# A change to a kernel

A Trainium2 kernel in raw Bass. Each change is traced through the code before it is run; then its result is given, and at the end why.

## The inputs

From the reference program:

~~~python
D_MODEL = 1024
BATCH = 1
SEQ = 1024
DEPTH = 2
DEC_BATCH = 8
DEC_SEQ = 8
PAST_LEN = 2048
PAGE_SIZE = 128
N_A = DEPTH // 2
N_B = DEPTH - N_A
D_RNN = D_MODEL
N_LRU_BLOCKS = 4
LRU_BW = D_RNN // N_LRU_BLOCKS
CONV_W = 4
C_GATE = 8.0
N_HEADS = 16
N_KV_HEADS = 4
HEAD_DIM = 64
GROUP = N_HEADS // N_KV_HEADS
WINDOW = 128
ATTN_BLOCK = WINDOW
N_BUCKETS = 32
MAX_DISTANCE = 128
D_FF = 3 * D_MODEL
FFN_CONV_W = 3
EPS = 1e-6
NEG_INF = -1e30
kernel_name = "yoco_rglru_swa_sink_convffn_step"
~~~

The reference program's inputs, by name, type and shape:

~~~text
x_prompt: float32 [1, 1024, 1024]
x_sample: float32 [8, 8, 1024]
state_lru_h: float32 [1, 8, 1024]
state_lru_conv: float32 [1, 8, 3, 1024]
state_ffn_conv: float32 [2, 8, 2, 3072]
cache_k_win: float32 [8, 128, 4, 64]
cache_v_win: float32 [8, 128, 4, 64]
a_norm: float32 [1, 1024]
a_w_in: float32 [1, 1024, 2048]
a_conv_w: float32 [1, 4, 1024]
a_conv_b: float32 [1, 1024]
a_gate_r_w: float32 [1, 4, 256, 256]
a_gate_r_b: float32 [1, 1024]
a_gate_i_w: float32 [1, 4, 256, 256]
a_gate_i_b: float32 [1, 1024]
a_lambda: float32 [1, 1024]
a_w_out: float32 [1, 1024, 1024]
kv_norm: float32 [1024]
w_kv: float32 [1024, 512]
b_kv: float32 [512]
k_norm: float32 [64]
b_norm: float32 [1, 1024]
w_q: float32 [1, 1024, 1024]
b_q: float32 [1, 1024]
q_norm: float32 [1, 64]
sinks: float32 [1, 16]
w_o: float32 [1, 1024, 1024]
b_o: float32 [1, 1024]
rel_bias: float32 [32, 16]
f_norm: float32 [2, 1024]
f_w_up: float32 [2, 1024, 6144]
f_conv_w: float32 [2, 3, 3072]
f_conv_b: float32 [2, 3072]
f_w_down: float32 [2, 3072, 1024]
~~~

## The kernel

This version passes the check below. Parts that the changes do not touch are left out, as marked.

~~~python
from contextlib import ExitStack
import numpy as np
import concourse.bass as bass
from concourse import mybir
P = 128
F32 = mybir.dt.float32
F32R = mybir.dt.float32r
ACT = mybir.ActivationFunctionType
ALU = mybir.AluOpType
AX_X = mybir.AxisListType.X
ds = bass.ds
D = 1024
SEQ = 1024
DEC_B = 8
DEC_T = 8
NS = DEC_B * DEC_T
T = SEQ + NS
KD = D // P
# ... lines 19 to 21 left out
FT = D_FF // P
FFN_W = 3
HEADS = 16
KV_HEADS = 4
HD = 64
WIN = 128
# ... lines 28 to 35 left out
FB = 6
# ... lines 37 to 46 left out
HT = T // 2
# ... lines 48 to 53 left out
KB = WIN + 1
# ... lines 55 to 60 left out
NFROW = 40
F_W, F_B, F_S = 0, 3, 4
class Tally:
    def __init__(self, eng, sem):
        self.eng, self.sem, self.at = eng, sem, 0
    def mark(self, ins):
        ins.then_inc(self.sem, 1)
        self.at = self.at + 1
    def settle(self):
        self.eng.wait_ge(self.sem, self.at)
# ... lines 71 to 73 left out
def build(nc, A):
    with ExitStack() as ctx:
        def sem(name):
            return ctx.enter_context(nc.semaphore(name))
        base = (nc.sbuf_base + 63) // 64 * 64
        top = [base]
        def at(name, shape, dt, offset):
            return nc.alloc_sbuf_tensor_at(name, shape, dt, offset=offset)
# ... lines 82 to 94 left out
        reg_w = top[0]
# ... lines 96 to 98 left out
        convin = take("convin", [P, 1120], F32)
# ... lines 100 to 107 left out
        fcol = take("fcol", [P, FT, NFROW], F32)
# ... lines 109 to 141 left out
        bias = at("bias", [P, HEADS, 2 * WIN], F32, reg_x)
# ... lines 143 to 162 left out
        rawu = [at("rawu0", [P, 2, 2, 4, P], F32, reg_w), at("rawu1", [P, 2, 2, 4, P], F32, reg_x + 4 * row)]
        slot_a = at("slot_a", [P, 2, 4, P], F32R, reg_w + 2 * KD * P * 4)
        slot_c = at("slot_c", [P, 2, 4, P], F32R, reg_w + 3 * KD * P * 4)
        slot_b = at("slot_b", [P, 2, 4, P], F32R, reg_w + 4 * KD * P * 4)
        wsum = at("wsum", [P, 2, 4, P], F32, reg_w + 5 * KD * P * 4)
# ... lines 168 to 170 left out
        def combo_tile(name, layer, offset):
            return at(f"{name}_{layer}", [P, 2, 4, HT], F32R, offset)
        combos = [{"B11": combo_tile("b11", v, early[v]), "T1": combo_tile("t1c", v, early[v] + 4 * row),
                   "B21": combo_tile("b21", v, early[v] + 8 * row), "B22": combo_tile("b22", v, late[v]),
# ... lines 175 to 181 stand in the diff
        def arena(name, layer, shape, dt, region, first):
            return at(f"{name}_{layer}", shape, dt, region[layer] + first * row)
        ring = [[arena(f"ring{r}", v, [P, 2, 3, HT], F32R, early, 3 * r) for r in range(4)] for v in range(2)]
# ... lines 185 to 189 left out
        part_sums = [t1, t2, sum_rest, convin]
# ... lines 191 to 232 left out
        hist_ready = sem("hist_ready")
        conv_done = sem("conv_done")
        stash_done = sem("stash_done")
        gelu_done = sem("gelu_done")
# ... lines 237 to 241 left out
        unit_raw = [sem(f"unit_raw{s}") for s in range(2)]
# ... lines 243 to 247 left out
        c11_out = sem("c11_out")
        u2_made = sem("u2_made")
        c12_made = sem("c12_made")
        c12_scaled = sem("c12_scaled")
        u3_made = sem("u3_made")
        c21_made = sem("c21_made")
        c22_made = sem("c22_made")
        ye_made = sem("ye_made")
# ... lines 256 to 261 stand in the diff
        h_lo = sem("h_lo")
        xc_hi = sem("xc_hi")
        xc_lo = sem("xc_lo")
# ... lines 265 to 334 left out
        def sp_view(buf, hist):
            w = SEQ + hist
            return buf[:, 0:w], buf[:, w:w + DEC_B * (DEC_T + hist)].rearrange("p (b t) -> p b t", b=DEC_B)
# ... lines 338 to 346 left out
        def root_scratch(m, last=False):
# ... lines 348 to 350 left out
        def requests(ap):
            return ap.rearrange("p (b t) -> p b t", b=DEC_B)
# ... lines 353 to 372 left out
        NP = len(PRODUCTS)
# ... lines 374 to 379 left out
        SB = NFB - 1
        DOWN = ("B11", "B21", "T1", "B22", "T2", "T3", "T4")
        NQ = 4 * NP
# ... lines 383 to 385 left out
        NCM = 4 * (KD // 2) + 4 * SB
# ... lines 387 to 389 left out
        def unit_no(layer, u):
            return FT * layer + u
# ... lines 392 to 401 left out
        def steps_done(layer, b, j, p):
            return ups_done(layer) + NQ * b + 4 * j + p + 1
        def down_combo_at(layer, b, name):
            return NC_ * layer + NCU + NP * b + DOWN.index(name) + 1
        def down_made_at(layer, b, name):
            return NCM * layer + 4 * (KD // 2) + 4 * b + ("T1", "T3", "T2", "T4").index(name) + 1
        def down_sum_at(layer, b, kind, p):
# ... lines 409 to 415 stand in the diff
            if copied_out(b, j):
                return p_copied, NCOPY * layer + 2 * FT + (4 if j == 5 else 0) + p + 1
# ... lines 418 to 431 stand in the diff
            half = slice(HT, T) if name in ("B22", "T2", "T3") else slice(0, HT)
            if name == "B11" and b == 0:
                return first_rows[:, :, half]
            return (part1 if name in ("B11", "T1", "T3") else part2)[layer][:, :, half]
        def pair_group(p):
            return group(PAIR_GROUP[p])
        def pair_sum(p, part):
            return part_sums[p][:, part * HT:(part + 1) * HT]
# ... lines 440 to 459 left out
        P1S, P5S, U2S, U3S = t1[:, 0:HT], t1[:, HT:T], t2[:, 0:HT], t2[:, HT:T]
        C12S = y[:, 0:HT]
        def hidden_row(par):
            return x[:, 6 + par, :]
        def weight_source(par, first, j):
# ... lines 465 to 467 left out
                return rawu[par][:, 1, 1, :, :]
            if j == 1 and first:
# ... lines 470 to 476 stand in the diff
            if tt >= FB * SB:
                return last_rows[layer][:, tt - FB * SB, :]
# ... lines 479 to 626 left out
        def _(eng):
# ... lines 628 to 726 left out
            def unit_load(layer, u):
# ... lines 728 to 731 left out
                elif u == 1:
                    eng.wait_ge(c_lo, combo_at(layer, "T4", "all"))
# ... lines 734 to 736 left out
                for s in range(2):
                    src = w_cols(A["f_w_up"][layer], s * D_FF + u * P).rearrange("p (i e) n -> p i e n", e=2)
                    for e in range(2):
                        eng.dma_start(rawu[par][:, s, e, :, :], src[:, :, e, :]).then_inc(unit_raw[par], 16)
            def ffn(layer, n0):
                down = A["f_w_down"][layer].rearrange("(k p) n -> p k n", p=P)
# ... lines 743 to 752 left out
                def stage(tt):
                    b, second = tt // FB, tt % FB >= 3
                    eng.wait_ge(h_stored, 16 * (FT * layer + tt + 1))
                    if tt >= 3:
                        eng.wait_ge(stage_in[tt % 3], staged(layer, tt - 3))
                    if tt < 3:
                        eng.wait_ge(c_lo, combo_at(layer, "T4", 3))
                    elif b == 0:
                        eng.wait_ge(prod, products_of(layer, gl) + 4)
                    elif b < SB:
                        eng.wait_ge(c_lo, down_combo_at(layer, b - 1, "T4" if second else "T3"))
                    else:
                        eng.wait_ge(prod, steps_done(layer, SB - 1, 4 if second else 3, 3))
                    eng.dma_start(stage_row(layer, tt), h_dram[:, tt, :]).then_inc(stage_in[tt % 3], 16)
                def pair_load(b, p):
                    if b > 0:
                        eng.wait_ge(w_lo, steps_done(layer, b - 1, 6, p))
                        eng.wait_ge(s_made, down_sum_at(layer, b - 1, "S3", p))
                    else:
                        eng.wait_ge(w_lo, products_of(layer, gl) if p < 2 else ups_done(layer))
# ... lines 773 to 784 stand in the diff
                        eng.wait_ge(c_made, down_made_at(layer, 0, "T3"))
                    elif k == 3:
                        eng.wait_ge(prod, ups_done(layer))
# ... lines 788 to 794 left out
                for u in range(FT):
# ... lines 796 to 799 left out
                    if u + 2 < FT:
                        unit_load(layer, u + 2)
                    if u == FT - 4:
# ... lines 803 to 812 stand in the diff
                back(7)
                for b in range(SB):
                    for tt in range(FB * (b + 1), FB * (b + 2)):
                        stage(tt)
# ... lines 817 to 938 left out
        def _(pe):
# ... lines 940 to 1282 left out
            def place_free(u):
# ... lines 1284 to 1287 left out
                kind, i, c = turns[m - 2]
# ... lines 1289 to 1356 left out
            def scores(p):
# ... lines 1358 to 1366 left out
                if b < NB:
                    k0, key = (0, (b - 1) * KB + 2) if b > 0 else (WIN - 1, 0)
# ... lines 1369 to 1411 left out
            def values(p):
# ... lines 1413 to 1418 left out
                if b < NB:
                    for h in range(0 if b > 0 else 1, 2):
                        for e in range(2):
                            h0, col = HD * e, ds((2 * a + e) * HD, HD)
# ... lines 1423 to 1425 left out
                else:
                    pe.wait_ge(cache_gap, 5)
                    pe.wait_ge(vnew_in, 16 * DEC_B)
                    for r in range(DEC_B):
                        c0 = 32 * r
                        for new in range(2):
                            for e in range(2):
                                h0, col, pt = HD * e, ds((2 * a + e) * HD, HD), pt_buffer(2 * p + e)
# ... lines 1434 to 1512 left out
        def _(act):
# ... lines 1514 to 1518 left out
            def prep(n, s, cols, phase=""):
                act.wait_ge(raw_ready[s], raw_count_at(n, phase))
                wait(act, bank_ready[3 * s + 2], n)
                act.activation(whi[s][:, 0:cols], raw[s][:, 0:cols], ACT.Copy).then_inc(hi_ready[s], 1)
# ... lines 1523 to 1548 left out
            def row_roots(c):
                for tt in range(3 * c, 3 * c + 3):
                    act.wait_ge(sq_done, tt + 1)
                for w, t0, t1_ in ((P, 3 * c, min(3 * c + 3, 8)), (NS, 8, 9))[:2 if c == 2 else 1]:
                    act.activation(in_sums[0:w, t0:t1_], in_sums[0:w, t0:t1_], ACT.Sqrt, scale=1.0 / D,
                                   bias=epst[0:w, 0:1]).then_inc(in_root, 1)
# ... lines 1555 to 1583 left out
            def evac_conv(s, n, hist, convs, stashes, buf=convin):
                gp, gs = sp_view(buf, hist)
# ... lines 1586 to 1595 left out
            def lru_block(c, first=False, last=False):
# ... lines 1597 to 1650 left out
                for m in range(2):
                    kt = 2 * c + m
                    for i, (t, (s, n, col)) in enumerate(zip(gate_tiles(c, m), gate_places(m))):
                        for ch in range(3):
# ... lines 1655 to 1657 left out
                            act.activation(t[:, chunk(ch)], bank(b, ch), ACT.Sigmoid,
                                           bias=pcol[:, ds(kt, 1), col]).then_inc(bank_free[b], 1)
# ... lines 1660 to 1741 left out
            def combo_hi(layer, name, i):
                p = 2 if i == "all" else i
                if name in ("B11", "B21", "B22"):
                    act.wait_ge(scaled, KD * layer + 2 * p + (1 if name == "B11" else 2))
                else:
                    act.wait_ge(c_made, NCM * layer + 4 * p + ("T1", "T3", "T2", "T4").index(name) + 1)
                if name in ("B22", "T2", "T3", "T4"):
                    act.wait_ge(bank_ready[5], (N_F0, N_F1)[layer])
                act.activation(combo_part(layer, name, i, 0), combo_source(name, i), ACT.Copy).then_inc(c_hi, 1)
            def weight_hi(layer, u, j):
                gu, par = unit_no(layer, u), u % 2
                if j in (0, 2, 6):
                    act.wait_ge(unit_raw[par], raw_in(layer, u))
# ... lines 1755 to 1760 left out
                elif u == 0 and j == 6:
                    act.wait_ge(c_lo, combo_at(layer, "T4", "all"))
                else:
                    act.wait_ge(prod, products_of(layer, gu) + (-3, -2, -1, 1, 2, 3, 0)[j])
                act.activation(SLOT[PRODUCTS[j][0]][:, 0, :, :], weight_source(par, u == 0, j), ACT.Copy).then_inc(w_hi, 1)
            def product_copy(layer, u, j):
                gu = unit_no(layer, u)
                act.wait_ge(prod, products_of(layer, gu) + j + 1)
                if u == 0:
                    act.wait_ge(sq_added, sq_base((1, 3)[layer]) + 3 * KD)
                wait(act, (u2_made, c22_made)[j], gu)
                act.activation(halved((P1S, P5S)[j]), group(j), ACT.Copy).then_inc(p_copied, 1)
# ... lines 1773 to 1779 stand in the diff
                else:
                    act.wait_ge(s_made, down_sum_at(layer, b, {2: "S1", 3: "S4", 4: "S2", 5: "S3"}[j], p))
                if (b, j) == (0, 0):
                    act.wait_ge(prod, products_of(layer, unit_no(layer, FT - 1)) + (5 if p < 2 else 6))
                elif (b, j) == (0, 1):
                    act.wait_ge(prod, ups_done(layer))
                else:
                    act.wait_ge(prod, steps_done(layer, b - (j == 0), (j - 1) % NP, p))
                act.activation(down_slot(b, j, p, layer)[:, 0, :, :], down_source(layer, j, p), ACT.Copy).then_inc(w_hi, 1)
            def down_combo_hi(layer, b, name):
                g = NP * b + DOWN.index(name)
                if name in ("B11", "B21", "B22"):
                    for r in range(3):
                        act.wait_ge(stage_in[r], staged(layer, FB * b + (0 if name == "B11" else 3) + r))
                else:
                    act.wait_ge(c_made, down_made_at(layer, b, name))
                if g < 4:
                    act.wait_ge(prod, products_of(layer, unit_no(layer, FT - 1)) + (1, 2, 3, 3)[g])
                else:
                    act.wait_ge(prod, steps_done(layer, (g - 4) // NP, (g - 4) % NP, 3))
                act.activation(down_combo(layer, b, name)[:, 0, :, :], down_combo_source(layer, b, name), ACT.Copy)\
                   .then_inc(c_hi, 1)
            def sum_copy(layer, j, p):
# ... lines 1803 to 1807 left out
                elif p == 3:
                    act.wait_ge(conv_done, 2 * (KD + done))
                    act.wait_ge(stash_done, KD + done)
                act.activation(halved(down_target(p, j)), pair_group(p), ACT.Copy).then_inc(p_copied, 1)
            def hidden_hi(layer, t):
                act.wait_ge(stage_in[t % 3], staged(layer, FB * SB + t))
                act.wait_ge(c_lo, down_combo_at(layer, SB - 1, "T4"))
                act.activation(hidden_big(layer)[:, t, :], last_rows[layer][:, t, :], ACT.Copy).then_inc(h_hi, 1)
            def entry(layer, n_first, phase):
# ... lines 1817 to 1819 left out
                def scale(k):
# ... lines 1821 to 1859 left out
                combo_hi(layer, "B22", 3)
                combo_hi(layer, "T2", "all")
                combo_hi(layer, "T2", 3)
# ... lines 1863 to 1865 left out
                combo_hi(layer, "T3", "all")
                combo_hi(layer, "T3", 3)
                weight_hi(layer, 0, 5)
                combo_hi(layer, "T4", "all")
                combo_hi(layer, "T4", 3)
# ... lines 1871 to 1876 stand in the diff
                act.wait_ge(fst_tr, STATE0[layer] + m + 1)
                act.activation(dst, view, ACT.Copy).then_inc(fst_cp, 1)
            def states_to_dram(layer):
# ... lines 1880 to 1888 left out
            def end_copy(m):
                act.wait_ge(tr_ready, NSET + m + 1)
                view, dst = end_out(m)
                act.activation(dst, view, ACT.Copy).then_inc(tr_act, 1)
            def ffn(layer, n0, phase):
                for u in range(1, FT):
# ... lines 1895 to 1900 left out
                    if last:
                        down_combo_hi(layer, 0, "B11")
                    product_copy(layer, u, 1)
                    weight_hi(layer, u, 4)
                    weight_hi(layer, u, 5)
# ... lines 1906 to 1940 stand in the diff
                else:
                    for i in range(KD // 2):
                        for s in range(2):
                            for c in range(3):
                                for kind, job in way_out(i, s, c):
                                    if kind == "f":
# ... lines 1947 to 1951 left out
                            if i < KD // 2 - 1:
                                prep(n0 + i + 1, s, FB * P, phase)
            ffn(0, N_F0, "")
            act.wait_ge(stash_done, KD + FT)
            def token_root(i):
                act.wait_ge(hmean, means_at(i) + 1)
                act.activation(hst[:, i % 2, :], head_sums(i), ACT.Sqrt, bias=epst[:, 0:1]).then_inc(hroot, 1)
# ... lines 1959 to 1962 left out
            def prep_out(m):
# ... lines 1964 to 1969 left out
                act.activation(dst, view, ACT.Copy).then_inc(prep_cp, 1)
# ... lines 1971 to 2115 left out
        def _(dve):
# ... lines 2117 to 2128 left out
            def prep(n, s, cols):
                dve.wait_ge(hi_ready[s], n + 1)
                dve.tensor_tensor(wlo[s][:, 0:cols], raw[s][:, 0:cols], whi[s][:, 0:cols].bitcast(F32), ALU.subtract)\
                   .then_inc(lo_ready[s], 1)
# ... lines 2133 to 2216 left out
            def conv(taps, hist, w, b, hists, free_banks, n, before, buf=convin, y=y, between=None):
                gp, gs = sp_view(buf, hist)
                before()
                for bk in free_banks:
                    dve.wait_ge(bank_free[bk], n + 1)
                dve.wait_ge(hist_ready, hists)
                yp, ys = y[:, 0:SEQ], requests(y[:, SEQ:T])
                for i in range(taps):
                    t = taps - 1 - i
                    for o, g, m in ((yp, gp[:, t:t + SEQ], "p"), (ys, gs[:, :, t:t + DEC_T], "s")):
                        if i == 0:
                            ins = dve.tensor_scalar(o, g, w(t), b, ALU.mult, ALU.add)
                        else:
                            ins = dve.scalar_tensor_tensor(o, g, w(t), o, ALU.mult, ALU.add)
                        if i < taps - 1:
                            seq.mark(ins)
                        else:
                            ins.then_inc(conv_done, 1)
                    if i == 0 and between:
                        between()
                    if i < taps - 1:
                        seq.settle()
            def lru_block(c, start, first=False, last=False):
# ... lines 2240 to 2262 left out
                def gated(m):
                    dve.wait_ge(bank_free[5 if both else 2], 4 * c + 3 + m)
                    tb = gate_tiles(c, m)[1]
                    ins = dve.tensor_tensor(tb, tb, block_input(m), ALU.mult)
# ... lines 2267 to 2353 left out
            def added(n, i, s, c, bias_col):
# ... lines 2355 to 2357 left out
                if bias_col is None:
                    ins = dve.tensor_tensor(xt, bank(b, c), xt, ALU.add)
                else:
                    ins = dve.scalar_tensor_tensor(xt, bank(b, c), pcol[:, ds(2 * i + s, 1), bias_col], xt,
# ... lines 2362 to 2399 left out
            def combo_lo(layer, name, i):
                dve.wait_ge(c_hi, combo_at(layer, name, i))
                dve.tensor_tensor(combo_part(layer, name, i, 1), combo_source(name, i), combo_part(layer, name, i, 0).bitcast(F32),
                                  ALU.subtract).then_inc(c_lo, 1)
# ... lines 2404 to 2409 left out
            def take_c11(layer, u):
                gu = unit_no(layer, u)
                dve.wait_ge(prod, products_of(layer, gu) + 3)
                dve.wait_ge(conv_done, 2 * (KD + gu))
                dve.wait_ge(stash_done, KD + gu)
                dve.tensor_tensor(halved(convin[:, FFN_W - 1:FFN_W - 1 + HT]), group(0), halved(rstd[:, 0:HT]), ALU.mult)\
                   .then_inc(c11_out, 1)
            def make_u2(layer, u):
# ... lines 2418 to 2420 left out
                dve.tensor_tensor(halved(U2S), group(2), halved(P1S), ALU.add).then_inc(u2_made, 1)
            def make_c12(layer, u):
# ... lines 2423 to 2425 left out
                dve.tensor_tensor(halved(C12S), group(1), halved(U2S), ALU.add).then_inc(c12_made, 1)
            def make_u3(layer, u):
                gu = unit_no(layer, u)
# ... lines 2429 to 2431 left out
                dve.tensor_tensor(halved(U3S), group(3), halved(U2S), ALU.add).then_inc(u3_made, 1)
            def make_c21(layer, u):
                gu = unit_no(layer, u)
                dve.wait_ge(prod, products_of(layer, gu) + 7)
                dve.wait_ge(u3_made, gu + 1)
# ... lines 2437 to 2449 stand in the diff
            def make_hidden(layer, u):
                gu, row_ = unit_no(layer, u), hidden_row(u % 2)
# ... lines 2452 to 2454 left out
                dve.tensor_tensor(row_, row_, y[:, :], ALU.mult).then_inc(h_made, 1)
            def down_weight_lo(layer, b, j, p):
                dve.wait_ge(w_hi, steps_done(layer, b, j, p))
                slot = down_slot(b, j, p, layer)
                dve.tensor_tensor(slot[:, 1, :, :], down_source(layer, j, p), slot[:, 0, :, :].bitcast(F32), ALU.subtract)\
                   .then_inc(w_lo, 1)
            def down_combo_lo(layer, b, name):
                dve.wait_ge(c_hi, down_combo_at(layer, b, name))
                tile = down_combo(layer, b, name)
                dve.tensor_tensor(tile[:, 1, :, :], down_combo_source(layer, b, name), tile[:, 0, :, :].bitcast(F32), ALU.subtract)\
                   .then_inc(c_lo, 1)
            def down_combo_make(layer, b, name):
                k2, t1_ = part2[layer], part1[layer][:, :, 0:HT]
                if name == "T2":
                    dve.wait_ge(c_lo, down_combo_at(layer, b, "B22"))
                    dve.wait_ge(c_made, down_made_at(layer, b, "T3"))
                    ins = dve.tensor_tensor(k2[:, :, HT:T], k2[:, :, HT:T], t1_, ALU.subtract)
                else:
                    dve.wait_ge(c_lo, down_combo_at(layer, b, "B21"))
                    dve.wait_ge(c_made, down_made_at(layer, b, "T2"))
                    ins = dve.tensor_tensor(k2[:, :, 0:HT], k2[:, :, HT:T], k2[:, :, 0:HT], ALU.subtract)
                ins.then_inc(c_made, 1)
            def down_take(layer, b, j, p):
# ... lines 2478 to 2489 left out
                if j == 6:
                    ins = dve.scalar_tensor_tensor(out, pair_group(p), -1.0, out, ALU.mult, ALU.add)
                else:
                    ins = dve.tensor_tensor(out, pair_group(p), out, ALU.add)
# ... lines 2494 to 2558 left out
            def ffn(layer, n0):
                for u in range(1, FT):
# ... lines 2561 to 2577 left out
                    make_c12(layer, u)
                    make_u3(layer, u)
                    if last:
# ... lines 2581 to 2590 stand in the diff
                    if q > 0 and not copied_out((q - 1) // NQ, (q - 1) % NQ // 4):
                        down_take(layer, (q - 1) // NQ, (q - 1) % NQ // 4, (q - 1) % 4)
                    if 0 < q < SB * NQ - 2:
                        down_weight_lo(layer, (q + 2) // NQ, (q + 2) % NQ // 4, (q + 2) % 4)
                    if q == 3:
# ... lines 2596 to 2625 stand in the diff
                                    if kind == "y" and job % 2 == 1:
                                        end_copy(job)
                            if i < KD // 2 - 1:
# ... lines 2629 to 2634 stand in the diff
            dve.memset(strip_in_sb[BUCKETS:BUCKETS + 1, FV:FV + HEADS], 1.0).then_inc(strip_one, 1)
            def kv_out(m, s, c):
                b = 3 * s + c
                dve.wait_ge(bank_ready[b], N_KV + m + 1)
                if m == 1:
                    dve.tensor_tensor((t1, t2)[s][:, chunk(c)], bank(b, c), rstd[:, chunk(c)], ALU.mult)\
# ... lines 2641 to 2643 left out
                if c == 2:
                    dve.tensor_tensor(kf[:, s, KS:KT], ps[:, b, 2 * WIN:2 * WIN + NS], rstd[:, SEQ:T], ALU.mult)
# ... lines 2646 to 2659 left out
            def spread_norm(i, c):
                dve.wait_ge(hspread, spreads_at(i) + c + 1)
                root = spread_out(i, c)
                if i >= 2:
                    q = qz[:, i - 2, chunk(c)]
                    dve.scalar_tensor_tensor(q, q, qkn[:, 0:1], root, ALU.mult, ALU.mult).then_inc(hnorm, 1)
# ... lines 2666 to 2671 left out
                dve.scalar_tensor_tensor(keys, keys, qkn[:, 1:2], root[:, 0:nb * WIN].rearrange("p (b q) -> p b q", b=nb),
                                         ALU.mult, ALU.mult).then_inc(hnorm, 1)
# ... lines 2674 to 2714 left out
            def before_exp(i):
# ... lines 2716 to 2732 left out
                if b < NB:
                    k0 = 0 if b > 0 else WIN - 1
# ... lines 2735 to 2825 left out
        def _(pool):
# ... lines 2827 to 2831 left out
            def add(v, k, c):
                pool.wait_ge(sq_done, sq_base(v) + 3 * k + c + 1)
                pool.wait_ge(sq_added, sq_base(v) + 3 * k + c - 2)
                pool.tensor_tensor(t2[:, chunk(c)], t2[:, chunk(c)], t1[:, chunk(c)], ALU.add).then_inc(sq_added, 1)
            def norm_lo(u, c, m):
                for k in range(1, KD, 2):
                    pool.wait_ge(xn_mult, 24 * u + 8 * c + k + 1)
                    pool.wait_ge(xn_hi, 24 * u + 8 * c + k + 1)
                    pool.tensor_tensor(m[1][k][:, chunk(c)], norm_buffer(u, 8 * c + k),
                                       m[0][k][:, chunk(c)].bitcast(F32), ALU.subtract).then_inc(xn_lo_pool, 1)
# ... lines 2842 to 2851 stand in the diff
                for c in range(3):
                    add(v, KD - 1, c)
                if v == 2:
                    bias_table()
# ... lines 2856 to 2861 left out
            def history(hist, src, convs, stashes, buf=convin):
                gp, gs = sp_view(buf, hist)
                wait(pool, conv_done, convs)
# ... lines 2865 to 2868 left out
                ins.then_inc(hist_ready, 1)
            def new_state(hist, dst_p, dst_s, b, n, buf):
                gp, gs = sp_view(buf, hist)
# ... lines 2872 to 2949 left out
            def weight_sum(layer, u, m):
                gu, par = unit_no(layer, u), u % 2
                a11, a12 = rawu[par][:, 0, 0, :, :], rawu[par][:, 0, 1, :, :]
                a21, a22 = rawu[par][:, 1, 0, :, :], rawu[par][:, 1, 1, :, :]
                s1 = wsum0[:, :, :] if u == 0 else wsum[:, 0, :, :]
                if m == 0:
                    pool.wait_ge(unit_raw[par], raw_in(layer, u))
                    if u > 0:
                        pool.wait_ge(w_lo, weights_at(layer, gu - 1, 5))
                    ins = pool.tensor_tensor(s1, a21, a22, ALU.add)
                elif m == 1:
# ... lines 2961 to 2963 left out
                    ins = pool.tensor_tensor(wsum[:, 1, :, :], s1, a11, ALU.subtract)
                elif m == 2:
                    pool.wait_ge(s_made, sums_of(layer, gu) + 2)
                    pool.wait_ge(w_lo, weights_at(layer, gu, 1))
                    ins = pool.tensor_tensor(wsum[:, 0, :, :], a12, wsum[:, 1, :, :], ALU.subtract)
                else:
                    pool.wait_ge(w_lo, weights_at(layer, gu, 3))
                    ins = pool.tensor_tensor(wsum[:, 0, :, :], a11, a21, ALU.subtract)
                ins.then_inc(s_made, 1)
            def combo(layer, i, m):
                k0, done = 2 * i, NCM * layer + 4 * i
                if m == 0:
                    pool.wait_ge(c_lo, combo_at(layer, "B11", i))
                    ins = pool.tensor_tensor(x_half(k0, 0), x_half(k0, 1), x_half(k0, 0), ALU.subtract)
                elif m == 1:
                    pool.wait_ge(scaled, KD * layer + k0 + 2)
                    pool.wait_ge(c_made, done + 1)
                    ins = pool.tensor_tensor(x_half(k0, 1), x_half(k0 + 1, 1), x_half(k0, 1), ALU.subtract)
                elif m == 2:
                    pool.wait_ge(c_lo, combo_at(layer, "T1", i))
                    ins = pool.tensor_tensor(x_half(k0, 0), x_half(k0 + 1, 1), x_half(k0, 0), ALU.subtract)
                else:
                    pool.wait_ge(c_lo, combo_at(layer, "B21", i))
                    pool.wait_ge(c_made, done + 3)
# ... lines 2988 to 2995 stand in the diff
                    if b > 0:
                        pool.wait_ge(w_lo, steps_done(layer, b - 1, 4, p))
                    else:
                        pool.wait_ge(prod, products_of(layer, unit_no(layer, FT - 1)) + 6)
                    ins = pool.tensor_tensor(total, a21, a22, ALU.add)
                elif kind == "S2":
                    pool.wait_ge(s_made, down_sum_at(layer, b, "S1", p))
                    pool.wait_ge(w_lo, steps_done(layer, b, 2, p))
                    ins = pool.tensor_tensor(total, total, a11, ALU.subtract)
                elif kind == "S4":
                    pool.wait_ge(s_made, down_sum_at(layer, b, "S2", p))
                    pool.wait_ge(w_lo, steps_done(layer, b, 1, p))
                    ins = pool.tensor_tensor(a12, a12, total, ALU.subtract)
                else:
                    pool.wait_ge(s_made, down_sum_at(layer, b, "S2", p))
                    pool.wait_ge(w_lo, steps_done(layer, b, 0, p))
                    ins = pool.tensor_tensor(a11, a11, a21, ALU.subtract)
                ins.then_inc(s_made, 1)
            def down_combo_make(layer, b, name):
                p1, p2 = part1[layer], part2[layer]
                k1 = first_rows[:, :, :] if b == 0 else p1
                if name == "T1":
# ... lines 3018 to 3029 stand in the diff
                if kind == "x12":
                    event, count = taken_at(layer, SB - 1, 4, p)
                    pool.wait_ge(event, count)
                    ins = pool.tensor_tensor(x_half(2 * p, 1), x_half(2 * p, 1), y2, ALU.add)
                elif kind == "y3":
                    event, count = taken_at(layer, SB - 1, 5, p)
                    pool.wait_ge(event, count)
                    ins = pool.tensor_tensor(y3, y3, y2, ALU.add)
                elif kind == "x22":
                    pool.wait_ge(finished, finished_at(layer, "y3", p))
                    ins = pool.tensor_tensor(x_half(2 * p + 1, 1), x_half(2 * p + 1, 1), y3, ALU.add)
                else:
                    pool.wait_ge(finished, finished_at(layer, "y3", p))
                    event, count = taken_at(layer, SB - 1, 6, p)
                    pool.wait_ge(event, count)
                    ins = pool.tensor_tensor(x_half(2 * p + 1, 0), x_half(2 * p + 1, 0), y3, ALU.add)
                ins.then_inc(finished, 1)
# ... lines 3047 to 3049 left out
            def unit_state(layer, u):
                gp, gs = sp_view(convin, 2)
                pool.wait_ge(conv_done, 2 * (KD + unit_no(layer, u)) + 2)
                pool.tensor_copy(fstash[:, u:u + 1, 0:2], gp[:, SEQ:SEQ + 2].rearrange("p (o w) -> p o w", o=1))
                pool.tensor_copy(fstash[:, u:u + 1, 2:18].rearrange("p o (b w) -> p (o b) w", b=DEC_B),
                                 gs[:, :, DEC_T:]).then_inc(stash_done, 1)
            def scale_c12(layer, u):
                gu = unit_no(layer, u)
                gp, gs = sp_view(convin, 2)
                pool.wait_ge(c12_made, gu + 1)
                pool.wait_ge(conv_done, 2 * (KD + gu))
                pool.tensor_tensor(gp[:, 2 + HT:2 + SEQ], C12S[:, 0:SEQ - HT], rstd[:, HT:SEQ], ALU.mult)
                pool.tensor_tensor(gs[:, :, 2:], requests(C12S[:, SEQ - HT:HT]), requests(rstd[:, SEQ:T]), ALU.mult)\
                    .then_inc(c12_scaled, 1)
            def make_c22(layer, u):
                gu = unit_no(layer, u)
                pool.wait_ge(u3_made, gu + 1)
                if u < 2:
                    pool.wait_ge(c_lo, combo_at(layer, "T4", 3))
# ... lines 3069 to 3102 left out
            def ffn(layer):
# ... lines 3104 to 3114 left out
                down_combo_make(layer, 0, "T1")
                down_combo_make(layer, 0, "T3")
                unit_state(layer, FT - 1)
                for b in range(SB):
# ... lines 3119 to 3122 left out
                        down_sum_make(layer, b, "S4", p)
                    for p in range(4):
                        down_sum_make(layer, b, "S3", p)
# ... lines 3126 to 3146 stand in the diff
            pool.memset(vp[:, :, :], 0.0).then_inc(vp_zero, 1)
            for i in range(NSTEP):
                if NB <= i < NB + 4:
# ... lines 3150 to 3159 left out
                pool.tensor_tensor(w, w, inv.broadcast_to([P, m, w.shape[2]]), ALU.mult).then_inc(p_ready, 1)
# ... lines 3161 to 3183 left out
def kernel(**inputs):
# ... lines 3185 to 3190 left out
    for name, a in [*inputs.items(), ("onehot", onehot_strip())]:
        a = _np.ascontiguousarray(a)
        arrays[f"in_{name}"] = a
        A[name] = nc.dram_tensor(f"in_{name}", a.shape, _mybir.dt.from_np(a.dtype), kind="ExternalInput").ap()
    for name, shape in _OUTS:
        A[name] = nc.dram_tensor(f"out_{name}", shape, _mybir.dt.float32, kind="ExternalOutput").ap()
# ... lines 3197 to 3199 left out
~~~

## The check

Each version is built for the chip and then run in the instruction-level simulator with its race detector on. The run must end, and the outputs must be finite and agree with the reference within bounds. A version can fail by a data race, a semaphore race, a deadlock, NaN or inf, wrong values, a read of memory that it has not written, or a refusal by the build. The simulator fills memory that was never written with NaN and refuses most reads of bytes that still belong to an earlier tile.

## Change 1, to the kernel above

~~~diff
--- before.py
+++ after.py
@@ -175,7 +175,7 @@
                    "T2": combo_tile("t2c", v, late[v] + 4 * row), "T3": combo_tile("t3c", v, late[v] + 8 * row),
                    "T4": combo_tile("t4c", v, reg_c)} for v in range(2)]
         first_rows = at("first_rows", [P, 3, T], F32, reg_x)
-        down_raw = [at(f"down_raw{p}", [P, 2, 2, 3, P], F32, reg_w + p * 12 * P * 4) for p in range(4)]
+        down_raw = [at(f"down_raw{p}", [P, 2, 3, 2, P], F32, reg_w + p * 12 * P * 4) for p in range(4)]
         later_slots = at("later_slots", [P, 4, 2, 3, P], F32R, reg_c)
         sum_rest = at("sum_rest", [P, T], F32, reg_c + 4 * 6 * P * 4)
         assert 4 * 6 * P + T <= 4 * T
@@ -256,6 +256,7 @@
         h_made = sem("h_made")
         h_stored = sem("h_stored")
         down_out = sem("down_out")
+        tap_made = sem("tap_made")
         finished = sem("finished")
         stage_in = [sem(f"stage_in{r}") for r in range(3)]
         h_hi = sem("h_hi")
@@ -409,7 +410,7 @@
             order = {"S1": p, "S2": 4 + 2 * p, "S4": 5 + 2 * p, "S3": 12 + p}
             return NSL * layer + 4 * FT + 16 * b + order[kind] + 1
         def down_raw_in(layer, b, p):
-            return 64 * ((FT // 2 + 2 * SB) * layer + FT // 2 + 2 * b + p // 2 + 1)
+            return 64 * (FT // 2) * (layer + 1) + 32 * (2 * SB * layer + 2 * b + p // 2 + 1)
         def copied_out(b, j):
             return b == 0 and j in (0, 5)
         def taken_at(layer, b, j, p):
@@ -418,14 +419,19 @@
             moved = [4 * (NP * c + i) + r for c in range(SB) for i in range(NP) for r in range(4) if not copied_out(c, i)]
             return down_out, len(moved) * layer + moved.index(4 * (NP * b + j) + p) + 1
         def finished_at(layer, kind, p):
-            order = {"x12": p, "y3": 4 + 2 * p, "x22": 5 + 2 * p, "x21": 12 + p}
-            return 16 * layer + order[kind] + 1
+            if p < 2:
+                order = {"x12": p, "y3": 2 + 2 * p, "x22": 3 + 2 * p, "x21": 6 + p}[kind]
+            else:
+                order = 4 * p + ("x12", "y3", "x22", "x21").index(kind)
+            return 16 * layer + order + 1
         def down_slot(b, j, p, layer):
             return (first_slots[layer] if (b, j) == (0, 0) else later_slots)[:, p, :, :, :]
+        def down_block(p, out, part):
+            return down_raw[p][:, part, :, out, :]
         def down_source(layer, j, p):
             if j in (2, 4):
                 return down_sum[layer][:, p, :, :]
-            return down_raw[p][:, 1 if j == 6 else 0, 0 if j in (0, 5) else 1, :, :]
+            return down_block(p, 1 if j == 6 else 0, 0 if j in (0, 5) else 1)
         def down_combo(layer, b, name):
             return ring[layer][(NP * b + DOWN.index(name)) % 4]
         def down_combo_source(layer, b, name):
@@ -470,7 +476,7 @@
                 return wsum0[:, :, :]
             return wsum[:, 1 if j == 4 else 0, :, :]
         def raw_in(layer, u):
-            return 64 * ((FT // 2 + 2 * SB) * layer + u // 2 + 1)
+            return 64 * (FT // 2 * layer + u // 2 + 1) + 32 * 2 * SB * layer
         def stage_row(layer, tt):
             if tt < 3:
                 return first_rows[:, tt, :]
@@ -773,12 +779,14 @@
                         eng.wait_ge(s_made, sums_of(layer, gl) if p < 2 else sums_of(layer, gl + 1))
                         if p > 0:
                             eng.wait_ge(prod, products_of(layer, gl) + (0, 4, 6, 5)[p])
-                    eng.wait_ge(unit_raw[p % 2], down_raw_in(layer, b, p) - 64)
-                    for s in range(2):
-                        for e in range(2):
-                            k0, col = FB * b + 3 * e, (2 * p + s) * P
-                            eng.dma_start(down_raw[p][:, s, e, :, :], down[:, k0:k0 + 3, col:col + P])\
-                               .then_inc(unit_raw[p % 2], 16)
+                    if b > 0 or p > 1:
+                        eng.wait_ge(unit_raw[p % 2], down_raw_in(layer, b, p) - 32)
+                    else:
+                        eng.wait_ge(unit_raw[p], raw_in(layer, FT - 2 + p))
+                    for e in range(2):
+                        k0 = FB * b + 3 * e
+                        eng.dma_start(down_raw[p][:, e, :, :, :].rearrange("p k s n -> p k (s n)"),
+                                      down[:, k0:k0 + 3, 2 * p * P:2 * (p + 1) * P]).then_inc(unit_raw[p % 2], 16)
                 def back(k):
                     if k < 3:
                         eng.wait_ge(c_lo, down_combo_at(layer, 0, "B11"))
@@ -803,10 +811,11 @@
                         for tt in range(3):
                             stage(tt)
                 pair_load(0, 1)
-                for tt in range(3, FB):
-                    stage(tt)
+                stage(3)
                 pair_load(0, 3)
                 pair_load(0, 2)
+                stage(4)
+                stage(5)
                 for k in (4, 6, 5, 3, 0, 2, 1):
                     back(k)
                 store(FT - 1)
@@ -1773,7 +1782,15 @@
             def gelu(layer, u):
                 gu = unit_no(layer, u)
                 act.wait_ge(conv_done, 2 * (KD + gu) + 2)
-                act.activation(y[:, :], y[:, :], ACT.Gelu_apprx_tanh).then_inc(gelu_done, 1)
+                bias_at = 20 * layer + F_B
+                act.activation(y[:, :], y[:, :], ACT.Gelu_apprx_tanh, bias=fcol[:, u, bias_at:bias_at + 1]).then_inc(gelu_done, 1)
+            def newest_tap(layer, u):
+                gu, tap = unit_no(layer, u), 20 * layer + F_W + FFN_W - 1
+                gp, gs = sp_view(convin, 2)
+                act.wait_ge(c11_out, gu + 1)
+                act.wait_ge(c12_scaled, gu + 1)
+                for out, g in ((y[:, 0:SEQ], gp[:, 2:2 + SEQ]), (requests(y[:, SEQ:T]), gs[:, :, 2:])):
+                    act.activation(out, g, ACT.Copy, scale=fcol[:, u, tap:tap + 1]).then_inc(tap_made, 1)
             def down_weight_hi(layer, b, j, p):
                 if j in (0, 1, 6):
                     act.wait_ge(unit_raw[p % 2], down_raw_in(layer, b, p))
@@ -1871,6 +1888,7 @@
                 weight_hi(layer, 0, 6)
                 weight_hi(layer, 1, 0)
                 weight_hi(layer, 1, 1)
+                newest_tap(layer, 0)
             entry(0, N_OUT, "")
             def state_copy(layer, m):
                 _, view, dst = state_jobs(layer)[m]
@@ -1906,35 +1924,41 @@
                     if last:
                         down_weight_hi(layer, 0, 0, 0)
                         down_weight_hi(layer, 0, 0, 1)
+                        newest_tap(layer, u)
+                        down_weight_hi(layer, 0, 0, 2)
                         down_combo_hi(layer, 0, "B21")
                     else:
                         weight_hi(layer, u + 1, 0)
                         weight_hi(layer, u + 1, 1)
+                        newest_tap(layer, u)
                 for q in range(SB * NQ):
                     b, j, p = q // NQ, q % NQ // 4, q % 4
                     if q > 0:
                         b1, j1, p1 = (q - 1) // NQ, (q - 1) % NQ // 4, (q - 1) % 4
                         if copied_out(b1, j1):
                             sum_copy(layer, j1, p1)
-                    if q + 2 < SB * NQ:
+                    if 0 < q < SB * NQ - 2:
                         down_weight_hi(layer, (q + 2) // NQ, (q + 2) % NQ // 4, (q + 2) % 4)
                     if q == 1:
                         gelu(layer, FT - 1)
-                    name_at = {4: "T1", 6: "B22", 11: "T2", 12: "T3", 14: "T4"}
-                    if q < 16:
-                        if q in name_at:
-                            down_combo_hi(layer, 0, name_at[q])
+                    name_at = {4: "T1", 6: "B22", 11: "T2", 12: "T3", 16: "T4"}
+                    if q in name_at:
+                        down_combo_hi(layer, 0, name_at[q])
+                    elif q == 18:
+                        down_combo_hi(layer, 1, "B11")
+                    elif q < 20:
+                        pass
                     elif q % 4 == 0 and q // 4 + 3 < SB * NP:
                         g = q // 4 + 3
                         down_combo_hi(layer, g // NP, DOWN[g % NP])
-                    elif q >= SB * NQ - 8:
-                        t = q - (SB * NQ - 8)
+                    elif q >= SB * NQ - 9:
+                        t = q - (SB * NQ - 9)
                         if t < FB:
                             hidden_hi(layer, t)
-                        else:
-                            prep(n0, t - FB, FB * P, phase)
+                        elif t > FB:
+                            prep(n0, t - FB - 1, FB * P, phase)
                 if layer == 0:
-                    act.wait_ge(finished, 16)
+                    act.wait_ge(finished, 8)
                     with act.Fori(0, KD // 2 - 1) as i:
                         residual(n0 + i, i, 2, C_KVN, sb, FB * P, phase)
                     last_residual(n0 + KD // 2 - 1, 2, C_KVN, split_b, KD * P, "")
@@ -2437,13 +2461,20 @@
                 wait(dve, h_stored, 16 * (gu - 1))
                 dve.scalar_tensor_tensor(halved(hidden_row(u % 2)[:, 0:HT]), group(2), -1.0, halved(U3S), ALU.mult, ALU.add)\
                    .then_inc(c21_made, 1)
-            def unit_conv(layer, u, between=None):
-                gu, col = unit_no(layer, u), 20 * layer
-                def inputs():
-                    dve.wait_ge(c11_out, gu + 1)
-                    dve.wait_ge(c12_scaled, gu + 1)
-                conv(FFN_W, 2, lambda t: fcol[:, u, col + F_W + t:col + F_W + t + 1], fcol[:, u, col + F_B:col + F_B + 1],
-                     KD + gu + 1, (), 0, inputs, between=between)
+            def unit_conv(layer, u):
+                gu, col = unit_no(layer, u), 20 * layer + F_W
+                gp, gs = sp_view(convin, 2)
+                dve.wait_ge(tap_made, 2 * (gu + 1))
+                dve.wait_ge(hist_ready, KD + gu + 1)
+                for t in (1, 0):
+                    for out, g in ((y[:, 0:SEQ], gp[:, t:t + SEQ]), (requests(y[:, SEQ:T]), gs[:, :, t:t + DEC_T])):
+                        ins = dve.scalar_tensor_tensor(out, g, fcol[:, u, col + t:col + t + 1], out, ALU.mult, ALU.add)
+                        if t == 1:
+                            seq.mark(ins)
+                        else:
+                            ins.then_inc(conv_done, 1)
+                    if t == 1:
+                        seq.settle()
             def scale_gelu(layer, u):
                 dve.wait_ge(gelu_done, unit_no(layer, u) + 1)
                 dve.tensor_tensor(y[:, :], y[:, :], rstd[:, :], ALU.mult).then_inc(ye_made, 1)
@@ -2581,10 +2612,10 @@
                         down_weight_lo(layer, 0, 0, 1)
                     else:
                         weight_lo(layer, u + 1, 1)
-                    def meanwhile():
+                    if last:
                         make_c21(layer, FT - 1)
                         down_weight_lo(layer, 0, 0, 2)
-                    unit_conv(layer, u, meanwhile if last else None)
+                    unit_conv(layer, u)
                 down_combo_lo(layer, 0, "B21")
                 for q in range(SB * NQ):
                     b = q // NQ
@@ -2596,30 +2627,32 @@
                         scale_gelu(layer, FT - 1)
                     elif q == 4:
                         make_hidden(layer, FT - 1)
-                    if q < 16:
-                        if q in (5, 7, 12, 13, 15):
-                            down_combo_lo(layer, 0, {5: "T1", 7: "B22", 12: "T2", 13: "T3", 15: "T4"}[q])
-                        if q in (9, 13):
+                    if q < 20:
+                        if q in (5, 7, 12, 13, 17, 19):
+                            name, to = {5: ("T1", 0), 7: ("B22", 0), 12: ("T2", 0), 13: ("T3", 0), 17: ("T4", 0),
+                                        19: ("B11", 1)}[q]
+                            down_combo_lo(layer, to, name)
+                        if q in (9, 15):
                             down_combo_make(layer, 0, "T2" if q == 9 else "T4")
-                    elif q < SB * NQ - 8:
+                    elif q < SB * NQ - 9:
                         t, g = q % NQ, (q - 1) // 4 + 3
                         if t in (2, 6) and b > 0:
                             down_combo_make(layer, b, "T2" if t == 2 else "T4")
                         if q % 4 == 1 and g < SB * NP:
                             down_combo_lo(layer, g // NP, DOWN[g % NP])
                     else:
-                        t = q - (SB * NQ - 8)
+                        t = q - (SB * NQ - 9)
                         if t < FB:
                             hidden_lo(layer, t)
-                        else:
-                            if t == FB:
+                        elif t > FB:
+                            if t == FB + 1:
                                 dve.wait_ge(w_lo, steps_done(layer, SB - 1, NP - 1, 3))
-                            prep(n0, t - FB, FB * P)
+                            prep(n0, t - FB - 1, FB * P)
                 down_take(layer, SB - 1, NP - 1, 3)
-                dve.wait_ge(finished, 16 * (layer + 1))
                 if layer == 1:
                     for i in range(KD // 2):
                         for s in range(2):
+                            dve.wait_ge(finished, 16 + min(8 + 4 * i, 16))
                             for c in range(3):
                                 added(n0 + i, i, s, c, None)
                                 for kind, job in way_out(i, s, c):
@@ -2629,6 +2662,7 @@
                                 prep(n0 + i + 1, s, FB * P)
                     return
                 with dve.Fori(0, KD // 2 - 1) as i:
+                    dve.wait_ge(finished, 4 * i + 8)
                     residual(n0 + i, i, FB * P, low=(1, C_KVN, sb))
                 last_residual(n0 + KD // 2 - 1, 2, 1, C_KVN, split_b, KD * P)
             ffn(0, N_F0)
@@ -2842,10 +2876,14 @@
             def bias_table():
                 pool.dma_start(strip_in_sb[0:BUCKETS, FV:FV + HEADS], A["rel_bias"]).then_inc(strip_in, 16)
                 pool.dma_start(strip_in_sb[:, 0:FV], A["onehot"]).then_inc(strip_in, 16)
-            def sum_squares(v):
+            def clear_squares():
+                pool.wait_ge(finished, 8)
                 for c in range(3):
                     seq.mark(pool.memset(t2[:, chunk(c)], 0.0))
                 seq.settle()
+            def sum_squares(v, cleared=False):
+                if not cleared:
+                    clear_squares()
                 with pool.Fori(0, KD - 1) as k:
                     for c in range(3):
                         add(v, k, c)
@@ -2988,8 +3026,7 @@
                     ins = pool.tensor_tensor(x_half(k0 + 1, 0), x_half(k0, 0), x_half(k0 + 1, 0), ALU.subtract)
                 ins.then_inc(c_made, 1)
             def down_sum_make(layer, b, kind, p):
-                a11, a12 = down_raw[p][:, 0, 0, :, :], down_raw[p][:, 0, 1, :, :]
-                a21, a22 = down_raw[p][:, 1, 0, :, :], down_raw[p][:, 1, 1, :, :]
+                a11, a12, a21, a22 = [down_block(p, out, part) for out in range(2) for part in range(2)]
                 total = down_sum[layer][:, p, :, :]
                 if kind == "S1":
                     pool.wait_ge(unit_raw[p % 2], down_raw_in(layer, b, p))
@@ -3018,12 +3055,14 @@
                     pool.wait_ge(c_lo, down_combo_at(layer, b, "B11"))
                     if b == 0:
                         pool.wait_ge(prod, products_of(layer, unit_no(layer, FT - 1)) + 5)
-                    ins = pool.tensor_tensor(p1[:, :, 0:HT], k1[:, :, HT:T], k1[:, :, 0:HT], ALU.subtract)
+                    for i in range(3):
+                        ins = pool.tensor_tensor(p1[:, i, 0:HT], k1[:, i, HT:T], k1[:, i, 0:HT], ALU.subtract)
                 else:
                     for r in range(3):
                         pool.wait_ge(stage_in[r], staged(layer, FB * b + 3 + r))
                     pool.wait_ge(c_made, down_made_at(layer, b, "T1"))
-                    ins = pool.tensor_tensor(p1[:, :, HT:T], p2[:, :, HT:T], k1[:, :, HT:T], ALU.subtract)
+                    for i in range(3):
+                        ins = pool.tensor_tensor(p1[:, i, HT:T], p2[:, i, HT:T], k1[:, i, HT:T], ALU.subtract)
                 ins.then_inc(c_made, 1)
             def finish(layer, kind, p):
                 y2, y3 = pair_sum(p, 0), pair_sum(p, 1)
@@ -3126,21 +3165,25 @@
                     if b < SB - 1:
                         down_combo_make(layer, b + 1, "T1")
                         down_combo_make(layer, b + 1, "T3")
-                for p in range(4):
+                for p in range(2):
                     finish(layer, "x12", p)
-                for p in range(4):
+                for p in range(2):
                     finish(layer, "y3", p)
                     finish(layer, "x22", p)
-                for p in range(4):
+                for p in range(2):
                     finish(layer, "x21", p)
+                if layer == 0:
+                    clear_squares()
+                for p in range(2, 4):
+                    for kind in ("x12", "y3", "x22", "x21"):
+                        finish(layer, kind, p)
             pool.wait_ge(z_last, 6)
             pool.wait_ge(hlast_done, KD)
             pool.wait_ge(tr_act, n_set_act)
             pool.wait_ge(tr_dve, n_set_dve)
             entry(0)
             ffn(0)
-            pool.wait_ge(finished, 16)
-            sum_squares(2)
+            sum_squares(2, True)
             for c in range(3):
                 norm_lo(1, c, split_b)
             pool.wait_ge(prep_tr, N_CK)
~~~

### Trace

1. Hunks in order.
 - `down_raw` becomes `[P, 2, 3, 2, P]`, same bytes and offsets.
 - A new semaphore `tap_made`.
 - `down_raw_in` and `raw_in` count 32 per pair load instead of 64, on `unit_raw`.
 - `finished_at` gets a new order; `down_block` indexes the new layout for `down_source`.
 - `pair_load` issues two DMAs instead of four; `stage(4)` and `stage(5)` move behind the pair loads.
 - `gelu` takes the bias from `fcol`; `newest_tap` writes `y` from `convin` on the Activation engine.
 - Combo and hidden steps shift in the `q` loops on Activation and Vector; `finished` waits shrink.
 - `unit_conv` is rewritten for taps 1 and 0.
 - Pool: `clear_squares` is split out of `sum_squares` with a wait on `finished`; `down_combo_make` works per row; `finish` is reordered; `sum_squares(2, True)`.

2. Layout. The old tile was indexed `[s, e]`; the new one is `[:, part, :, out, :]`. The list `for out in range(2) for part in range(2)` gives (0,0), (0,1), (1,0), (1,1), which are a11, a12, a21, a22 as before. For `j == 6` the source is out 1, part 1, again as before. The DMA target merges adjacent `s n` into 256 columns, matching columns `2*p*P:2*(p+1)*P`. The layout closes.

3. Counts on `unit_raw`. FT = 24, so each parity gets 12 unit loads of 64 per layer. The three down blocks (24/6 less one) give 6 pair loads of 32, or 192. `down_raw_in(0, 0, 0)` = 768 + 32 = 800, and p = 2 gives 832. `raw_in(1, 0)` = 64*13 + 192 = 1024: 768 + 192 + 64. Each load waits for the preceding total, and for b = 0, p < 2 that total is `raw_in(layer, FT - 2 + p)` = 768 in layer 0. No two loads share a wait ambiguously.

4. `newest_tap`. Does it overwrite `C12S` in `y` while Pool reads it? It waits `c12_scaled`, which the second Pool instruction of `scale_c12` raises. It reads the columns `take_c11` wrote (`c11_out`) and those `scale_c12` wrote. Each unit raises `tap_made` by 2, and `unit_conv` waits `2 * (gu + 1)`. The next writes of `convin` wait `conv_done`, which follows the tap. The two tap-1 operations are marked and settled before tap 0; tap 0 raises `conv_done` twice, so the total of 2 per unit is kept. The bias moves into the Gelu, applied once; the Trainium skill's ScalarE page states that an ACTIVATE computes `func(scale * in + bias)` with per-partition pointer operands. Who orders the `fcol` load before this engine's read is in lines left out.

5. Last unit. Activation issues down weights 0 and 1, the tap, then weight 2, then `B21`. Vector makes c12 before it needs weight 2, so the tap can be met without weight 2. At q = 0 nothing is issued, q = 1 issues index 3 and q = 81 index 83 (SB*NQ = 84), the same sequence as before. `stage(4)` now follows a load waiting for product 6, which the printed lines do not make depend on `T3`. This closes as far as it is printed.

6. Combos. Activation now does T4 at 16 and block 1's `B11` at 18, then g = 8 at q = 20. Vector does T4 at 17, `B11` at 19, and g = 8 at q = 21. T4 is made at 15, after T2 at 9. The `c_hi` order stays g = 0..20. At the end, q = 75..80 does the six hidden rows, and q = 82 and 83 the two `prep` calls, as before. Closed.

7. `finished`. Issue order gives x12: 0, 1; y3/x22: 2, 3, 4, 5; x21: 6, 7; then pairs 2 and 3 at 8..15. `finished_at` gives the same numbers. Vector's `4 * i + 8` gives 8, 12, 16 for i = 0, 1, 2, each at least what pair i needs. Layer 1 gives 24, 28, 32, 32, also enough. Pairs 2 and 3 still use `sum_rest` and `convin` while the residual starts; the places of `split_b` and of the output staging are left out.

8. The per-row Pool instructions raise `c_made` only on the third. Each Q7 core finishes its share of one instruction before starting the next, and an instruction completes when all eight cores are done (the Trainium skill's GPSIMD reference), so the third completion covers the first two. Closed.

9. `clear_squares` begins with `pool.wait_ge(finished, 8)`, and `sum_squares(v, cleared=False)` calls it unless told otherwise. For v = 2 the call is `sum_squares(2, True)` and the clear runs in `ffn(0)` after eight `finish` calls, so `finished` reaches 8 and t2 is free of pair 1. That use closes.

10. Question: what of the other values of v? The body tests `if v == 2: bias_table()`, so it is written with other values in mind. Squares exist before the first FFN: `product_copy` for unit 0 waits `sq_added >= sq_base((1, 3)[layer]) + 3 * KD`, which is v = 1 in layer 0, and `sq_added` is raised in Pool's `add`. The printed caller of `add` is `sum_squares`. A call for v = 1 takes the default and so enters `clear_squares`.

11. Test at that point. `finished` is raised only by `finish`, on Pool, inside `ffn(0)`, which follows `entry(0)` in Pool's own stream. At v = 1 the value is 0, and Pool waits for 8. Pool's queue cannot reach the increments behind that wait. The old code had the corresponding wait, `pool.wait_ge(finished, 16)`, outside `sum_squares`, only in front of v = 2. The call for v = 1 itself stands in left-out lines, which is the one unproved link; the `v == 2` test and the `(1, 3)[layer]` counts point to it. For v = 3 the wait would already be met, because 16 was reached.

12. Weighing. The layout, the counts, the tap and the finish order close. The remaining overlap of early residuals with unseen buffers is only possible, and comes later. The Pool wait on its own future increments is met first and on every schedule: Pool stops before `sq_added` advances for v = 1, Activation then stops in unit 0's `product_copy`, and the rest follows. The forecast is a hang.

Verdict before the run: it deadlocks (chance of passing: 14 in 100).

### Result

The version passed the check. It also gave the right result on a Trainium2 chip.

## Why change 1 passed

A near version deadlocked:

~~~text
DeadlockException: Deadlock detected!
simulate(): machine quiescent with 8 timeline(s) still parked — deadlock:
  Core 0: DVE waits for PE, PE waits for DVE.
  The program has branches, so an instruction said to be still to come may never run.
  Core 0: DVE is stuck at I-17727 (EventSemaphore, just before kernel.py:2462): prod (Sem173) is 16 and must be >= 168. PE I-3858 (Matmult, kernel.py:1183) adds 1 on each pass of its loop, and PE is stuck in that loop at I-24329; 237 more instructions would add to it.
[cut]
~~~

From that version to this one:

~~~diff
--- before.py
+++ after.py
@@ -2613,4 +2613,5 @@
                     else:
                         weight_lo(layer, u + 1, 1)
+                    if last:
                         make_c21(layer, FT - 1)
                         down_weight_lo(layer, 0, 0, 2)
~~~

The place where the near version breaks is Vector's last-unit work. The change drops the `meanwhile` callback, so `make_c21(layer, FT - 1)` now stands directly in the `u` loop before `unit_conv`. The second `if last:` is what keeps it out of the other 22 trips.

The near version lacks that one line, so the two calls fall into the `else` branch and run at `u` = 1. There `make_c21` waits `products_of(layer, gu) + 7` for unit 23. With seven products per unit that is 7 * 23 + 7 = 168, the message's number. `prod` is 16: units 0 and 1 (14) plus two products of unit 2. Vector had just done `weight_lo(layer, u + 1, 1)`, and the missing later low weights of unit 2 likely hold PE. Each then waits for the other, as the message says.

In the passing version the wait is met: at `u` = 23 all of that unit's products can be issued before `unit_conv`. The following `down_weight_lo(layer, 0, 0, 2)` needs Activation's part, which stands behind `newest_tap`. That needs only `c11_out` and `c12_scaled`, and `make_c12` comes earlier in Vector's loop. The deciding rule, from code and message, is that an engine's stream must not wait on a count that needs its own later instructions.

The trace in hindsight. Steps 10 to 12 went wrong. Step 10 took `if v == 2: bias_table()` and `(1, 3)[layer]` as showing a call of `sum_squares` for v = 1 with the default `cleared=False`. Those lines show that squares with index 1 are summed and that `sum_squares` is written for a v other than 2, which v = 3 alone would explain. They do not show that `sum_squares` is called for 1 before any `finish`. Step 11 named this "the one unproved link", yet step 12 ranked the hang as met "on every schedule". The pass refutes it: every wait in `clear_squares` that ran was met, so no call entered it ahead of the first eight `finish` steps in Pool's stream. Which calls exist is not printed.

Step 5 checked the tap against weight 2 but never quoted the second `if last:` or tested `make_c21`'s wait on `prod`, the place the near version broke. The printed loop and `products_of(layer, gu) + 7` were enough for that. The counts in steps 3, 6 and 7 recount correctly. The early-residual overlap that step 12 left possible raised no race in the passing run.

To carry over. When a callback for the last trip is inlined into an unrolled loop, check which branch each moved call falls in, and compare its wait with what the same engine must still issue. A forecast of a hang should not rest on a call that is not printed.
